# A change to a kernel

A Trainium2 kernel in raw Bass. Each change is traced through the code before it is run; then its result is given, and at the end why.

## The inputs

From the reference program:

~~~python
D_MODEL = 1024
BATCH = 1
SEQ = 256
DEPTH = 2
N_MEM = 256
HEAD_DIM = 64
N_MEM_HEADS = 4
MEM_WIDTH = N_MEM_HEADS * HEAD_DIM
CONV_WIDTH = D_MODEL - MEM_WIDTH
CONV_K = 3
N_Q_HEADS = CONV_WIDTH // HEAD_DIM
N_KV_HEADS = 4
GROUP = N_Q_HEADS // N_KV_HEADS
Q_WIDTH = N_Q_HEADS * HEAD_DIM
KV_WIDTH = N_KV_HEADS * HEAD_DIM
A_PROJ = 3 * CONV_WIDTH + MEM_WIDTH
B_PROJ = Q_WIDTH + MEM_WIDTH
WINDOW = 128
BLOCK = 128
REL_BUCKETS = 32
REL_MAX_DIST = 128
D_FF = ((8 * D_MODEL + 3 * 256 - 1) // (3 * 256)) * 256
N_A = DEPTH // 2
N_B = DEPTH - N_A
EPS = 1e-5
N_MIXERS = 2
N_ML_LAYERS = (DEPTH + 1) // 2
N_NSA_LAYERS = DEPTH // 2
RMS_EPS = 1e-6
LN_EPS = 1e-6
NEG_INF = -1e30
ML_INNER = 2 * D_MODEL
ML_HEADS = 4
ML_DH = ML_INNER // ML_HEADS
ML_CONV = 4
ML_QKV_BLK = 4
ML_NBLK = ML_INNER // ML_QKV_BLK
ML_CHUNK = 64
NSA_HEADS = 16
NSA_GROUPS = 4
NSA_HPG = NSA_HEADS // NSA_GROUPS
NSA_DK = 64
NSA_DV = 64
NSA_INNER = NSA_HEADS * NSA_DV
ROPE_DIM = NSA_DK // 4
def setup_inputs(seed=0):
    out = dict(first_inputs(seed))
    for name, value in second_inputs(seed + 1).items():
        if name != "x":
            out[name + "_2"] = value
    return out
def setup_inputs(seed=0):
    import zlib
    import numpy as np
    out = dict(_drawn_inputs(seed))
    spreads = {}
    factors = {'kv_norm': 3.934,
     'b_sinks': 6.75,
     'mem_norm': 7.967,
     'ml_conv_b_2': 3.077,
     'ml_ln_w_2': 5.395,
     'ml_skip_2': 8.0,
     'nsa_norm_2': 8.0,
     'nsa_b_gate_2': 8.0,
     'nsa_cmp_pe_2': 4.659,
     'final_norm_2': 2.957}
    for name, (base, spread) in spreads.items():
        noise = np.random.default_rng([zlib.crc32(name.encode()), seed]).standard_normal(out[name].shape)
        drawn = base * np.exp(spread * noise) if base else spread * noise
        out[name] = __import__('jax').numpy.asarray(drawn.astype(out[name].dtype))
    for name, factor in factors.items():
        out[name] = (out[name] * factor).astype(out[name].dtype)
    return out
~~~

## The kernel

This version passes the check below. Parts that the changes do not touch are left out, as marked.

~~~python
from contextlib import ExitStack
import numpy as np
import concourse.bass as bass
from concourse import mybir
F32 = mybir.dt.float32
F32R = mybir.dt.float32r
ALU = mybir.AluOpType
ACT = mybir.ActivationFunctionType
AX_X = mybir.AxisListType.X
P = 128
T = 256
D = 1024
KC = D // P
# ... lines 14 to 21 left out
ML_HEADS = 4
ML_CH = 16
ML_SCALE = 512 ** -0.5
NCMP = 15
# ... lines 26 to 39 left out
        self.u, self.n, self.bank, self.free = u, n, bank, free
_units = 0
_chunks = []
def _plan(entries, banks):
    global _units
    out = {}
    for i, e in enumerate(entries):
# ... lines 47 to 50 left out
        bank = banks[len(out) % len(banks)] if isinstance(banks, list) else banks(e)
# ... lines 52 to 71 left out
FG = FC // 2
# ... lines 73 to 85 left out
Z_EARLY = (ML_CH - 2, ML_CH - 1)
Z_LATE = ML_CH - 2
def _ml_bank(e):
# ... lines 89 to 96 stand in the diff
PN = _plan(N_PRE, lambda e: N_BANKS[N_PRE.index(e)])
# ... lines 98 to 105 stand in the diff
Y_FFN0 = 8
Y_B = Y_FFN0 + FG
Y_FFN1 = Y_B + 8
Y_ML = Y_FFN1 + FG
Y_N = Y_ML + ML_CH
# ... lines 111 to 114 left out
BY_HALF = ((0, 0), (1, 0), (0, 1), (1, 1))
# ... lines 116 to 129 left out
def build(nc, xT, x_d, memT, mem_d, stream, cols_d, ident_d, causal_d, bias_d, swamask_d, rope_d, sel_d, bd_d, mlw_d,
          gsel_d, gatew_d, w1_d, w2_d, rows_d, out):
    with ExitStack() as ctx:
        def sem(name):
            return ctx.enter_context(nc.semaphore(name))
# ... lines 135 to 137 left out
        def region(nbytes):
            at = top[0]
            top[0] += (nbytes + 31) // 32 * 32
            assert top[0] <= room, (top[0], room)
            return at
        def place(name, at, shape, dt=F32):
            return nc.alloc_sbuf_tensor_at(name, shape, dt, offset=base + at)
        def own(name, shape, dt=F32):
            n = int(np.prod(shape[1:])) * 4
            return place(name, region(n), shape, dt)
# ... lines 148 to 152 left out
        hxa = place("hxa", hxa_at, [P, KC, 2, T], F32R)
# ... lines 154 to 160 left out
        Rm = place("Rm", rm_at, [P, T])
        partner = place("partner", rm_at, [P, T])
        std_at = region(T * 4)
        cols = own("cols", [P, NCOLS])
        ident = own("ident", [P, P])
# ... lines 166 to 172 stand in the diff
        gain2 = own("gain2", [P, KC])
        mcol = own("mcol", [P, 8])
        mssq, mstd, mrt = mcol[:, 0:2], mcol[:, 2:4], mcol[:, 4:6]
        ssq = own("ssq", [P, 8, 2])
        std2 = own("std2", [P, 8, 2])
# ... lines 178 to 180 left out
        diag = own("diag", [P, 2, P])
        nmax = own("nmax", [P, 2, 6])
        sums = own("sums", [P, 3, 6])
        coef = own("coef", [P, 3, 6])
        esink = own("esink", [P, 2, 4])
# ... lines 186 to 198 stand in the diff
        hxb = place("hxb", C, [P, KC, 2, T], F32R)
# ... lines 200 to 205 stand in the diff
        mv = place("mv", E + 4096, [P, 2, 2, T])
        kb = place("kb", E + 8192, [P, 2, T])
        vb = place("vb", E + 10240, [P, 2, T])
        cu = place("cu", E + 8192, [P, T + 2])
        t_u = place("t_u", E + 9248, [P, T])
# ... lines 211 to 233 left out
        mbd = place("mbd", A + 8192, [P, ML_CH, P])
        bdv = place("bdv", F, [P, ML_CH, P])
        xpad = place("xpad", F + 8192, [P, 4, T + 3])
        gsel = place("gsel", F + 12352, [P, 36])
        cacc = place("cacc", C + 16384, [P, T])
# ... lines 239 to 245 stand in the diff
        g_e = place("g_e", A + 3072, [4, T])
# ... lines 247 to 265 stand in the diff
        h1t = place("h1t", E + 10240, [P, P])
        zs = place("zs", F + 8192, [P, 8, T])
        nq = place("nq", Dr, [P, 8, T])
        nqr = place("nqr", Dr + 8192, [P, 8, T])
        kk = place("kk", E, [P, 4, T])
# ... lines 271 to 289 left out
        ps = ctx.enter_context(nc.psum_tensor("ps", [P, 8, 512], F32))
        def col(name, i=0, n=1, rows=slice(0, P)):
            if name == "final1*ml":
                return gain2[:, i:i + 1]
            a = COLS[name][0] + i
            return cols[rows, a:a + n]
# ... lines 296 to 301 left out
        wh_ready, wl_ready, unit_done, proj_taken = (
# ... lines 303 to 308 left out
        x_turned, ssq_ready, std2_ready, rt2_ready, diag_ready, rrow_made, rrow_ready, x1_ready, out_ready, half_ready, xo_made, last_ready = (
            sem(n) for n in ("x_turned", "ssq_ready", "std2_ready", "rt2_ready", "diag_ready", "rrow_made",
                             "rrow_ready", "x1_ready", "out_ready", "half_ready", "xo_made", "last_ready"))
        xg_ready, ms_ready = sem("xg_ready"), sem("ms_ready")
        hi_ready, lo_ready = sem("hi_ready"), sem("lo_ready")
        swamask_landed = sem("swamask_landed")
        silu_ready, prod_ready, yhi_ready, y_ready, acc_done = (
            sem(n) for n in ("silu_ready", "prod_ready", "yhi_ready", "y_ready", "acc_done"))
        gu_copied, gu_taken, gate_ready, gate_scaled, h_ready = (
            sem(n) for n in ("gu_copied", "gu_taken", "gate_ready", "gate_scaled", "h_ready"))
        scores_ready, rowmax_ready, exp_ready, probs_ready, nsinks_ready = (
            sem(n) for n in ("scores_ready", "rowmax_ready", "exp_ready", "probs_ready", "nsinks_ready"))
        turned, pT_copied, pair_out = (sem(n) for n in ("turned", "pT_copied", "pair_out"))
        conv_ready, xconv_ready, qk_ready, qk_copied, v_done, vmean_ready, skip_ready, mbd_ready, gw8_ready, gw8_zeroed = (
            sem(n) for n in ("conv_ready", "xconv_ready", "qk_ready", "qk_copied", "v_done", "vmean_ready",
# ... lines 324 to 338 stand in the diff
            sem(n) for n in ("n_scored", "n_max", "n_cmax", "n_exp", "n_cexp", "n_coef", "n_sel", "n_win", "n_cmp",
                             "n_turned", "n_copied", "n_out", "n_zeroed"))
        glog_done, glog_copied, glog_turned, glog_ready, gexp_ready = (
            sem(n) for n in ("glog_done", "glog_copied", "glog_turned", "glog_ready", "gexp_ready"))
        blk_ready, h1_sum, h1_silu, h1_turned, h1_ready, cmp_sum, cmp_ready = (
# ... lines 344 to 351 stand in the diff
            return zlo[:, c, :] if c < 8 else zhi[:, c - 8, :]
# ... lines 353 to 360 left out
        class Chain:
            def __init__(self, eng, s):
                self.eng, self.sem, self.n = eng, s, 0
# ... lines 364 to 420 left out
        def _(pe):
            def weights(u):
                pe.wait_ge(wl_ready, u + 1)
# ... lines 424 to 432 left out
            def project_part(s, bank, hx, k0, k1, first=None):
                for k in range(k0, k1):
                    if first is not None:
                        pe.wait_ge(lo_ready, first + k + 1)
                    mm = three(ps[:, bank, 0:T], s % RING, slice(k * P, k * P + P), hx,
                               (slice(None), k, 0), (slice(None), k, 1), start=(k == 0), stop=(k == KC - 1))
                return mm
# ... lines 440 to 462 left out
            def accumulate(u, s, yk, first, last, order=BY_HALF, done=True):
                weights(u)
                for t, half in order:
                    tok = slice(t * P, t * P + P)
                    o = ps[:, 2 * t + half, :]
                    wc = slice(512 * half, 512 * half + 512)
                    pe.matmul(o, y[:, yk, 0, tok], wh[:, s % RING, wc], start=first, stop=False,
                              skip_group_check=True)
                    pe.matmul(o, y[:, yk, 1, tok], wh[:, s % RING, wc], start=False, stop=False,
                              skip_group_check=True)
                    mm = pe.matmul(o, y[:, yk, 0, tok], wl[:, s % RING, wc], start=False, stop=last,
                                   skip_group_check=True)
                    if last and (t, half) != (1, 1):
                        mm.then_inc(acc_done, 1)
                if done:
                    mm.then_inc(unit_done, 1)
# ... lines 479 to 604 left out
            def ffn(plan, f, rnd, y0, hs, row):
# ... lines 606 to 611 left out
                def group(g, i=None):
                    def at(n, per):
# ... lines 614 to 703 left out
            for c in range(ML_CH + 3):
# ... lines 705 to 715 left out
                if c == 3:
                    pe.wait_ge(proj_taken, PM["z", Z_EARLY[1]].n + 1)
                if c >= 3:
                    chunk(c - 3)
            def ml_scores(h):
                pe.wait_ge(qk_copied, 4 * h + 4)
                if h >= 2:
                    pe.wait_ge(ml_weighed, h - 1)
# ... lines 724 to 728 left out
                                   start=(c == 0), stop=(c == 3))
# ... lines 730 to 741 stand in the diff
            pe.wait_ge(gsel_landed, 16)
            pe.matmul(ps[0:36, 3, 0:T], gsel[:], gq[:], start=True, stop=True).then_inc(gsum_ready, 1)
# ... lines 744 to 781 stand in the diff
                        pe.wait_ge(ml_weighed, 3)
                    project(PM["z", c], hxa)
            def ml_out(a, b):
                for c in range(a, b):
                    pe.wait_ge(y_ready, Y_ML + c + 1)
                    u = PM_OUT["out", c]
                    accumulate(u, u, c % 4, c == 0, c == ML_CH - 1)
            ml_rows(0)
# ... lines 790 to 820 stand in the diff
                for t in range(16):
                    for kv in range(2):
                        at = (16 * kv + t) * 4 * NCMP
                        mm = pe.matmul(ps[HD * kv:HD * kv + HD, 1, 0:P], blocks64[:, at:at + HD], w1[:, kv, t, :],
# ... lines 825 to 919 left out
            def n_values(p):
# ... lines 921 to 926 left out
                for step in range(6):
                    for h in range(2):
# ... lines 929 to 932 left out
                        v, moving, at = ((vs[:, 0, gc], pt[:, 0:T], 0), (vs[:, 1, gc], pt[:, T:384], P),
# ... lines 934 to 1001 left out
        def _(act):
# ... lines 1003 to 1008 left out
            def ahead(u):
                if u + AHEAD < UNITS:
                    split(u + AHEAD)
# ... lines 1012 to 1030 left out
            def root_table():
                act.activation(warm, eps[:, 0:1], ACT.Sqrt)
# ... lines 1033 to 1244 left out
            for c in range(ML_CH + 3):
                if c < ML_CH:
                    if c == 0:
# ... lines 1248 to 1251 left out
                        for t in range(2):
                            e = act.activation(std2[:, Q_ML, t:t + 1], ssq[:, Q_ML, t:t + 1], ACT.Sqrt,
                                               bias=eps[:, 1:2], scale=ms[:, t:t + 1])
# ... lines 1255 to 1274 left out
                if c >= 3:
                    b = c - 3
                    act.wait_ge(qk_ready, b + 1)
                    act.activation(mq[:, b, :], ps[:, b % 2, 0:T], ACT.Copy).then_inc(qk_copied, 1)
# ... lines 1279 to 1287 stand in the diff
            act.activation(gq[:], ps[:, 3, 0:T], ACT.Copy).then_inc(gq_copied, 1)
            for c in range(2):
                act.wait_ge(proj_taken, PM["z", c].n + 1)
                act.activation(z_of(c), z_of(c), ACT.Silu).then_inc(silu_ready, 1)
# ... lines 1292 to 1304 stand in the diff
                for c in range(a, b):
                    ahead(PM["z", c].u)
            def gate_silu(a, b):
                for c in range(a, b):
                    act.wait_ge(proj_taken, PM["z", c].n + 1)
# ... lines 1310 to 1350 stand in the diff
            square_sums(Q_NSA, 4)
            root2(Q_NSA, 1)
            for j, e in enumerate(N_PRE):
# ... lines 1354 to 1357 left out
                if j == 9:
                    act.wait_ge(glog_done, 1)
                    act.activation(glog[:], ps[0:48, 4, T:2 * T], ACT.Copy).then_inc(glog_copied, 1)
                if j == 11:
                    act.wait_ge(glog_ready, 1)
                    act.activation(gates[:], gates[:], ACT.Exp, scale=-1.0).then_inc(gexp_ready, 1)
            def n_exps(t):
# ... lines 1365 to 1367 left out
                for st in range(2):
                    o = slice(st * P, st * P + P + st * P)
                    for b in range(2):
                        e = act.activation(nprob[:, t % 3, 384 * b + o.start:384 * b + o.stop],
                                           ps[:, 2 * (t % 2) + b, o], ACT.Exp, scale=-1.0,
                                           bias=nmax[:, t % 2, 2 * b + st:2 * b + st + 1],
                                           accum_out=sums2[:, t // 2 % 2, 4 * (t % 2) + 2 * b + st:
# ... lines 1375 to 1448 left out
            act.activation(std2[:, Q_FINAL2, 0:1], ssq[:, Q_FINAL2, 0:1], ACT.Sqrt, bias=eps[:, 1:2],
                           scale=1.0 / D).then_inc(std2_ready, 1)
# ... lines 1451 to 1456 left out
            act.activation(std2[:, Q_FINAL2, 1:2], ssq[:, Q_FINAL2, 1:2], ACT.Sqrt, bias=ms[:, 1:2],
                           scale=1.0 / D).then_inc(std2_ready, 1)
# ... lines 1459 to 1464 left out
        def _(dve):
            link = Chain(dve, dve_chain)
# ... lines 1467 to 1470 left out
            def ahead(u):
                if u + AHEAD < UNITS:
                    low(u + AHEAD, u + AHEAD + 1)
# ... lines 1474 to 1510 left out
            def take(c, dst, r, scale=None):
                take_from(c.u, c.bank, dst, r, scale)
# ... lines 1513 to 1587 left out
            def ffn(plan, f, q, y0, rnd, u_last, gain, stage, row, between, later=None):
# ... lines 1589 to 1592 left out
                def group(g, i=None):
                    def at(n, per):
# ... lines 1595 to 1714 left out
                    take_a(e)
# ... lines 1716 to 1721 stand in the diff
            ffn(PF0, 0, Q_FFN0, Y_FFN0, 0, PA_OUT["out", 7], "ffn0", 2, ROW_F0, gate_weights)
# ... lines 1723 to 1796 left out
            ahead(PF1["out", FC - 1])
# ... lines 1798 to 1805 stand in the diff
            for c in range(ML_CH + 4):
                if c < ML_CH:
                    xp = xpad[:, c % 4, :]
                    ch = PM["x", c]
# ... lines 1810 to 1849 left out
                if ML_CH < c <= ML_CH + 2:
                    take(PM["z", c - ML_CH - 1], z_of(c - ML_CH - 1), Rm)
            dve.wait_ge(gsum_ready, 1)
            dve.tensor_scalar(g_i[:], ps[0:4, 3, 0:T], col("bif", rows=slice(0, 4)), None, ALU.add)
# ... lines 1854 to 1871 stand in the diff
                w = h_w[:, h % 2, :]
                dve.tensor_scalar(w[:, 0:T], ps[:, 2, 0:T], gcol[:, 0, h:h + 1], 0.0, ALU.add, ALU.min)
                dve.tensor_scalar(w[:, T:T + P], ps[:, 2, P:T], gcol[:, 1, h:h + 1], 0.0, ALU.add, ALU.min)\
                    .then_inc(ml_log_decayed, 1)
            def weigh(h):
                dve.wait_ge(ml_masked, h + 1)
                dve.wait_ge(ml_scored, h + 1)
                dve.scalar_tensor_tensor(out=h_s[:, h % 2, :], in0=ps[:, h % 2, 0:384], scalar=ML_SCALE,
                                         in1=h_w[:, h % 2, 0:384], op0=ALU.mult, op1=ALU.mult).then_inc(ml_weighed, 1)
            def gate_chunks(a, b):
                for c in range(a, b):
                    ahead(PM["z", c].u)
# ... lines 1884 to 1978 stand in the diff
            ahead(PM_OUT["out", ML_CH - 1])
            def rotate():
# ... lines 1981 to 1984 left out
                dve.tensor_tensor(kk[:], kk[:], p4, ALU.add).then_inc(q_roped, 4)
                dve.tensor_tensor(nqr[:, 7, :], nqr[:, 7, :], rope[:, 1, :], ALU.mult)
                link(dve.tensor_tensor(nqr[:, 0, :], nq[:, 0, :], rope[:, 0, :], ALU.mult))
                dve.tensor_tensor(nqr[:, 0, :], nqr[:, 0, :], nqr[:, 7, :], ALU.add).then_inc(q_roped, 1)
# ... lines 1989 to 2034 left out
            def n_maxima(t):
# ... lines 2036 to 2044 left out
                for b in range(2):
                    for st in range(2):
                        sa = ps[:, 2 * (t % 2) + b, st * P:st * P + P + st * P]
                        e = dve.tensor_tensor_reduce(out=sa, in0=sa, in1=causal[:, P - st * P:2 * P], scale=-1.0,
                                                     scalar=-NEG, op0=ALU.add, op1=ALU.min,
                                                     accum_out=nmax[:, t % 2, 2 * b + st:2 * b + st + 1])
# ... lines 2051 to 2156 left out
            def add(p):
# ... lines 2158 to 2175 left out
            for half in range(2):
# ... lines 2177 to 2180 left out
                if half == 0:
                    dve.wait_ge(ssq_ready, 2 * Q_FINAL2 + 2)
                    dve.tensor_scalar(ms[:, 1:2], ms[:, 0:1], 1.0 / D, EPS2, ALU.mult, ALU.add).then_inc(half_ready, 1)
            invert_token(1)
            dve.wait_ge(xo_made, 2)
            dve.tensor_scalar(xo[:, 0:640], xo[:, 0:640], rt2[:, Q_FINAL2, 1:2], None, ALU.mult).then_inc(out_ready, 1)
# ... lines 2187 to 2193 stand in the diff
            pool.dma_start(swamask[:], swamask_d).then_inc(swamask_landed, 16)
            pool.wait_ge(swamask_landed, 16)
            for h in range(12):
                pool.wait_ge(unit_done, PF0["gu", 0, 0] + 8 + 4 * h)
                pool.dma_start(biasm[:, h, :], bias_d[:, h, :]).then_inc(bias_landed, 16)
                pool.wait_ge(bias_landed, 16 * (h + 1))
                nc.gpsimd.tensor_tensor(biasm[:, h, :], biasm[:, h, :], swamask[:], ALU.add).then_inc(bias_ready, 1)
            pool.wait_ge(x_ready, 12)
            pool.dma_start(grow1[:], rows_d[0]).then_inc(grow1_landed, 16)
# ... lines 2203 to 2222 stand in the diff
            pool.dma_start(grow2[:], rows_d[1]).then_inc(grow2_landed, 16)
            def blocks(kv, kc):
# ... lines 2225 to 2321 left out
def lay_out(a):
# ... lines 2323 to 2327 left out
    def col(v):
        return np.asarray(v).reshape(-1, P).T
# ... lines 2330 to 2362 left out
    bias = np.asarray(a["rel_bias"])[bucket].transpose(0, 2, 1)
    inv = f(500000.0) ** (-np.arange(0, 16, 2, dtype=f) / f(16))
    ang = np.arange(T, dtype=f)[:, None] * inv[None, :].astype(f)
    rope = np.zeros((P, 2, T), f)
    rope[:, 0] = 1
    for b in (0, HD):
        for e in range(8):
# ... lines 2370 to 2376 stand in the diff
    w = np.asarray(a["ml_w_v_2"])[0].reshape(ML_CH, 32, 4, 4)
# ... lines 2378 to 2384 left out
    own = np.repeat(np.repeat(np.eye(32, dtype=f), 4, 0), 4, 1)
# ... lines 2386 to 2416 left out
~~~

## The check

Each version is built for the chip and then run in the instruction-level simulator with its race detector on. The run must end, and the outputs must be finite and agree with the reference within bounds. A version can fail by a data race, a semaphore race, a deadlock, NaN or inf, wrong values, a read of memory that it has not written, or a refusal by the build. The simulator fills memory that was never written with NaN and refuses most reads of bytes that still belong to an earlier tile.

## Change 1, to the kernel above

~~~diff
--- before.py
+++ after.py
@@ -89,8 +89,7 @@
     kind, c = e
     if kind == "x":
         return 4 + c % 3
-    return ({Z_EARLY[0]: 3, Z_EARLY[1]: 7, Z_LATE - 2: 0, Z_LATE - 1: 5}.get(c)
-            if c >= Z_LATE - 2 else 5 + c if c < 2 else 4 if c == 3 else (5, 3)[c % 2])
+    return {0: 5, 1: 6, 2: 5, Z_LATE - 2: 0, Z_EARLY[0]: 3, Z_EARLY[1]: 7}.get(c, (3, 4)[c % 2])
 PM = _plan([("x", c) for c in range(3)] + [("z", c) for c in Z_EARLY] + [("x", c) for c in range(3, ML_CH)]
            + [("z", c) for c in range(Z_LATE)], _ml_bank)
 PM_OUT = _plan([("out", c) for c in range(ML_CH)], [])
@@ -98,8 +97,9 @@
 PN.update(_plan(_flat(N_FILL), lambda e: 6 if e == ("z", 0) else 7))
 PN_OUT = _plan(OUT_ORDER, [])
 UNITS = _units
-Z_BEFORE = [(4, 5), (6, 8), (9, 10), (11, 14)]
+Z_BEFORE = [(4, 5), (6, 8), (9, 10), (11, 12)]
 Z_BEHIND = [(5, 6), (8, 9), (10, 11), (14, 14)]
+Z_LAST = (12, 14)
 PAIRS = [("mem", 0, c) for c in range(2)] + [("swa", 0, c) for c in range(6)] + [("mem", 1, c) for c in range(2)]
 PAIRS_A, PAIRS_B = (0, 2), (2, 10)
 Y_A_SLOTS = [0, 1, 2, 3, 4, 6, 5, 7]
@@ -166,7 +166,7 @@
         ones = own("ones", [P, P])
         causal = own("causal", [P, 2 * P])
         rope = own("rope", [P, 2, T])
-        sel4 = own("sel4", [36, 4, P])
+        sel4 = own("sel4", [P, 4, P], F32R)
         w2 = own("w2", [P, 2, HD])
         eps = own("eps", [P, 4])
         warm = eps[:, 3:4]
@@ -186,13 +186,15 @@
         gates = own("gates", [P, 2, 48])
         gcol = own("gcol", [P, 2, 4])
         vmean = own("vmean", [P, 2])
+        emcol = own("emcol", [P, 2, 4])
+        hcol = own("hcol", [P, ML_HEADS, 5, 2])
         gwh = own("gwh", [P, KC, 48], F32R)
         gwl = own("gwl", [P, KC, 48], F32R)
         A = region(16384)
         B = region(16384)
         C = region(17792)
         Dr = region(16384)
-        E = region(16384)
+        E = region(16512)
         F = region(12 * 384 * 4)
         y = place("y", A, [P, 8, 2, T], F32R)
         ajunk = place("ajunk", A, [P, D])
@@ -200,6 +202,7 @@
         mem = place("mem", Dr + 8192, [P, KC, T])
         hxm = place("hxm", B, [P, KC, 2, T], F32R)
         gatew = place("gatew", E + 13824, [P, KC, 48])
+        sel_raw = place("sel_raw", E + 8192, [P, 4, P])
         memx = place("memx", C, [P, 2, D])
         qm = place("qm", Dr, [P, 8, T])
         mk = place("mk", E, [P, 2, 2, T])
@@ -239,7 +242,7 @@
         xconv = place("xconv", B, [P, ML_CH, T])
         mq = place("mq", C, [P, ML_CH, T])
         skipx = place("skipx", Dr, [P, ML_CH, T])
-        mvt = place("mvt", E, [P, 2, ML_CH * P])
+        mvt = place("mvt", E, [P, 2, ML_HEADS, 516])
         g_f = place("g_f", A, [4, T])
         g_i = place("g_i", A + 1024, [4, T])
         g_n = place("g_n", A + 2048, [4, T])
@@ -247,19 +250,15 @@
         g_F = place("g_F", A + 4096, [4, T])
         g_g = place("g_g", A + 5120, [4, T])
         g_M = place("g_M", A + 6144, [4, T])
-        g_em = place("g_em", A + 7168, [36, T])
+        gt = place("gt", A + 7168, [36, T])
         h_s = place("h_s", A + 8192, [P, 2, 384])
-        h_em = place("h_em", A + 8192 + 3072, [P, 2, T])
-        h_r = place("h_r", A + 8192 + 5120, [P, T])
-        h_a = place("h_a", A + 8192 + 6144, [P, T])
-        h_t = place("h_t", A + 8192 + 7168, [P, T])
-        h_sq = place("h_sq", F, [P, 4, T])
+        mrow = place("mrow", A + 8192 + 3072, [P, T], F32R)
+        h_n = place("h_n", F, [P, 2, 512])
         h_w = place("h_w", F + 4096, [P, 2, 512])
         zlo = place("zlo", xsq_at, [P, 8, T])
         zhi = place("zhi", F + 8192, [P, 8, T])
         zpre = place("zpre", F + 16384, [P, 2, T])
         gq = place("gq", A, [P, T])
-        h_p = place("h_p", std_at, [P, T])
         w1 = place("w1", B, [P, 2, 16, P])
         blocks64 = place("blocks64", F, [P, 32 * 4 * NCMP + 4])
         blk = blocks64[:, 0:32 * 4 * NCMP].rearrange("p (v t g c) -> p v t g c", v=2, t=16, g=4)
@@ -324,15 +323,15 @@
                              "skip_ready", "mbd_ready", "gw8_ready", "gw8_zeroed"))
         gsel_landed = sem("gsel_landed")
         gq_copied = sem("gq_copied")
-        gsum_ready, g_negabs, g_ln, g_ready, g_m, g_em_ready, g_turned, gcol_ready = (
-            sem(n) for n in ("gsum_ready", "g_negabs", "g_ln", "g_ready", "g_m", "g_em_ready", "g_turned",
-                             "gcol_ready"))
-        ml_scored, ml_rows_made, ml_rows_copied, ml_log_decayed, ml_decayed, ml_masked, ml_weighed, v_centred = (
-            sem(n) for n in ("ml_scored", "ml_rows_made", "ml_rows_copied", "ml_log_decayed", "ml_decayed",
-                             "ml_masked", "ml_weighed", "v_centred"))
-        ml_summed, ml_den_ready, ml_squared, ml_parted, ml_part_copied, ml_sq_summed, ml_var_ready, ml_std_ready, ml_normed, ml_done = (
-            sem(n) for n in ("ml_summed", "ml_den_ready", "ml_squared", "ml_parted", "ml_part_copied", "ml_sq_summed", "ml_var_ready",
-                             "ml_std_ready", "ml_normed", "ml_done"))
+        gsum_ready, g_negabs, g_ln, g_ready, g_m, em_ready, g_turned, gcol_ready, ones_set = (
+            sem(n) for n in ("gsum_ready", "g_negabs", "g_ln", "g_ready", "g_m", "em_ready", "g_turned",
+                             "gcol_ready", "ones_set"))
+        ml_scored, ml_rows_made, ml_log_decayed, ml_decayed, ml_masked, ml_weighed, v_centred = (
+            sem(n) for n in ("ml_scored", "ml_rows_made", "ml_log_decayed", "ml_decayed", "ml_masked", "ml_weighed",
+                             "v_centred"))
+        ml_summed, ml_squared, ml_var_ready, ml_std_ready, ml_coef_ready, ml_first_scaled, ml_second_scaled, ml_turned, ml_done = (
+            sem(n) for n in ("ml_summed", "ml_squared", "ml_var_ready", "ml_std_ready", "ml_coef_ready",
+                             "ml_first_scaled", "ml_second_scaled", "ml_turned", "ml_done"))
         partners_zeroed, k_partners, q_partner, q_cos, q_sin, q_roped = (
             sem(n) for n in ("partners_zeroed", "k_partners", "q_partner", "q_cos", "q_sin", "q_roped"))
         n_scored, n_max, n_cmax, n_exp, n_cexp, n_coef, n_sel, n_win, n_cmp, n_turned, n_copied, n_out, n_zeroed = (
@@ -344,8 +343,16 @@
             sem(n) for n in ("blk_ready", "h1_sum", "h1_silu", "h1_turned", "h1_ready", "cmp_sum", "cmp_ready"))
         z_tanh, z_silu, cs_made = (sem(n) for n in ("z_tanh", "z_silu", "cs_made"))
         dve_chain, act_chain, out_stored = sem("dve_chain"), sem("act_chain"), sem("out_stored")
-        def em_of(h):
-            return ps[:, (7, 3)[h], 0:T] if h < 2 else ps[:, 4, T:2 * T]
+        def head_sums(t):
+            if t == 0:
+                return ps[:, 5:7, 0:T]
+            return ps[:].rearrange("p b c -> p (b c)")[:, 6 * 512 + T:7 * 512 + T].rearrange("p (f c) -> p f c", f=2)
+        def by_halves(tile):
+            return tile.rearrange("p (f c) -> p f c", f=2)
+        def head_values(st, h):
+            return mvt[:, st, h, :].rearrange("p (f c) -> p f c", f=2)[:, :, 0:T]
+        def turned_chunk(c):
+            return ps[:, (5, 7)[c // 2], c % 2 * T:c % 2 * T + T]
         def z_of(c):
             if c < 2:
                 return zpre[:, c, :]
@@ -730,12 +737,8 @@
                 mm.then_inc(ml_scored, 1)
             def ml_rows(h):
                 if h >= 1:
-                    pe.wait_ge(ml_rows_copied, h)
                     pe.wait_ge(ml_log_decayed, h)
-                if h >= 2:
-                    pe.wait_ge(ml_var_ready, h - 1)
-                pe.matmul(ps[:, 2, 0:T], sel4[0:4, h, :], g_M[:], start=True, stop=True)
-                pe.matmul(em_of(h), sel4[32:36, h, :], g_em[32:36, :], start=True, stop=True).then_inc(ml_rows_made, 1)
+                pe.matmul(ps[:, 2, 0:T], sel4[:, h, :], mrow[:], start=True, stop=True).then_inc(ml_rows_made, 1)
             pe.wait_ge(qk_copied, ML_CH)
             ml_scores(0)
             pe.wait_ge(gq_copied, 1)
@@ -744,38 +747,36 @@
             ml_scores(1)
             project(PM["z", 2], hxa)
             project(PM["z", 3], hxa)
+            pe.wait_ge(v_centred, ML_HEADS)
             pe.wait_ge(g_ready, 1)
             for st in range(2):
-                mm = pe.transpose(ps[:, 3, T + 4 * st:T + 4 * st + 4], g_g[0:4, st * P:st * P + P], ident[0:4, 0:4])
+                mm = pe.transpose(ps[:, 2, T + 36 * st:T + 36 * st + 36], gt[:, st * P:st * P + P], ident[0:36, 0:36])
             mm.then_inc(g_turned, 1)
-            pe.wait_ge(v_centred, ML_HEADS)
-            pe.wait_ge(g_em_ready, 1)
+            pe.wait_ge(g_m, 1)
             def ml_values(h):
                 pe.wait_ge(ml_weighed, h + 1)
-                pe.wait_ge(v_centred, h + 1)
-                if 1 <= h < ML_HEADS - 1:
-                    pe.wait_ge(ml_rows_copied, h + 2)
-                if h >= 1:
-                    pe.wait_ge(ml_normed, h)
+                if h == 0:
+                    pe.wait_ge(ones_set, 1)
+                else:
+                    pe.wait_ge(ml_done, 4 * h)
                 s = h_s[:, h % 2, :]
-                pe.matmul(ps[:, 4, 0:T], ones[:], s[:, 0:T], start=True, stop=False)
-                pe.matmul(ps[:, 4, P:T], ones[:], s[:, T:T + P], start=False, stop=True)
+                first, second = mvt[:, 0, h, :], mvt[:, 1, h, :]
+                pe.matmul(ps[:, 5, 0:T + 2], s[:, 0:P], first[:, 0:T + 2], start=True, stop=True)
+                pe.matmul(ps[:, 6, 0:T], s[:, 0:P], first[:, T + 2:2 * T + 2], start=True, stop=True)\
+                    .then_inc(ml_summed, 1)
+                pe.matmul(ps[:, 7, 0:T + 2], s[:, P:T], first[:, 0:T + 2], start=True, stop=False)
+                pe.matmul(ps[:, 7, 0:T + 2], s[:, T:T + P], second[:, 0:T + 2], start=False, stop=True)
+                pe.matmul(ps[:, 6, T:2 * T], s[:, P:T], first[:, T + 2:2 * T + 2], start=True, stop=False)
+                pe.matmul(ps[:, 6, T:2 * T], s[:, T:T + P], second[:, T + 2:2 * T + 2], start=False, stop=True)\
+                    .then_inc(ml_summed, 1)
+            def ml_turn(h):
+                pe.wait_ge(ml_first_scaled, h + 1)
+                pe.wait_ge(ml_second_scaled, h + 1)
                 for c in range(4):
-                    o = 6 + c // 2
-                    a = c % 2 * T
-                    v = slice((4 * h + c) * P, (4 * h + c) * P + P)
-                    pe.matmul(ps[:, o, a:a + T], mvt[:, 0, v], s[:, 0:T], start=True, stop=False)
-                    mm = pe.matmul(ps[:, o, a + P:a + T], mvt[:, 1, v], s[:, T:T + P], start=False, stop=True)
-                mm.then_inc(ml_summed, 1)
-            def ml_part(h):
-                pe.wait_ge(ml_den_ready, h + 1)
-                pe.wait_ge(ml_squared, h + 1)
-                for c in range(4):
-                    mm = pe.matmul(ps[32 * c:32 * c + 32, 4, T:2 * T], ones[:, 0:32], h_sq[:, c, :], start=True, stop=True)
-                mm.then_inc(ml_parted, 1)
-            def ml_var(h):
-                pe.wait_ge(ml_part_copied, h + 1)
-                pe.matmul(ps[:, 4, T:2 * T], ones[:], h_p[:], start=True, stop=True).then_inc(ml_sq_summed, 1)
+                    for t in range(2):
+                        at = (c if t == 0 else (c + 2) % 4) * P
+                        mm = pe.transpose(turned_chunk(c)[:, t * P:t * P + P], h_n[:, t, at:at + P], ident[:])
+                mm.then_inc(ml_turned, 1)
             def gate_chunks(a, b):
                 for c in range(a, b):
                     if c == Z_LATE - 2:
@@ -790,31 +791,22 @@
             for h in range(ML_HEADS):
                 if 0 < h < ML_HEADS - 1:
                     ml_scores(h + 1)
+                    ml_turn(h - 1)
                 if h == 0:
                     gate_chunks(*Z_BEFORE[h])
                 if h + 1 < ML_HEADS:
                     ml_rows(h + 1)
                 if h >= 1:
                     gate_chunks(*Z_BEFORE[h])
+                if h == ML_HEADS - 1:
+                    ml_turn(h - 1)
+                    gate_chunks(*Z_LAST)
                 ml_values(h)
-                if h < ML_HEADS - 1:
-                    z = PM["z", Z_BEHIND[h][0]]
-                    pe.wait_ge(proj_taken, z.free)
-                    if h == 0:
-                        pe.wait_ge(ml_rows_copied, 2)
-                    weights(z.u)
-                    project_part(z.u, z.bank, hxa, 0, 5)
-                    ml_part(h)
-                    project_part(z.u, z.bank, hxa, 5, KC).then_inc(unit_done, 1)
-                else:
-                    u = PM_OUT["out", 0]
-                    pe.wait_ge(proj_taken, PM["z", Z_LATE - 1].n + 1)
-                    pe.wait_ge(y_ready, Y_ML + 1)
-                    accumulate(u, u, 0, True, False, [(0, 0), (0, 1)], False)
-                    ml_part(h)
-                    accumulate(u, u, 0, True, False, [(1, 0), (1, 1)])
-                ml_var(h)
-            ml_out(1, ML_CH)
+                gate_chunks(*Z_BEHIND[h])
+            pe.wait_ge(proj_taken, PM["z", Z_LATE - 2].n + 1)
+            ml_out(0, 2)
+            ml_turn(ML_HEADS - 1)
+            ml_out(2, ML_CH)
             def compress():
                 pe.wait_ge(w1_landed, 16)
                 pe.wait_ge(blk_ready, 4)
@@ -1279,9 +1271,8 @@
                     if b % 4 == 3:
                         act.wait_ge(v_done, b + 1)
                         for st in range(2):
-                            act.activation(mvt[:, st, 512 * (b // 4):512 * (b // 4) + 512], ps[:, (2, 7)[st], :],
-                                           ACT.Copy, scale=-1.0 / 512, accum_out=vmean[:, st:st + 1])\
-                                .then_inc(vmean_ready, 1)
+                            act.activation(head_values(st, b // 4), by_halves(ps[:, (2, 7)[st], :]), ACT.Copy,
+                                           scale=-1.0 / 512, accum_out=vmean[:, st:st + 1]).then_inc(vmean_ready, 1)
                     act.activation(skipx[:, b, :], xconv[:, b, :], ACT.Copy, scale=col("skip", b))\
                         .then_inc(skip_ready, 1)
             act.wait_ge(v_done, ML_CH)
@@ -1292,13 +1283,12 @@
             act.wait_ge(g_negabs, 1)
             link(act.activation(g_e[:], g_n[:], ACT.Exp))
             act.activation(g_e[:], g_e[:], ACT.Ln, bias=eps[0:4, 2:3]).then_inc(g_ln, 1)
-            act.wait_ge(g_m, 1)
-            act.activation(g_em[32:36, :], g_n[:], ACT.Exp, scale=-1.0).then_inc(g_em_ready, 1)
+            act.wait_ge(g_turned, 1)
+            act.activation(emcol[:], ps[:, 2, T:T + 72].rearrange("p (s h) -> p s h", s=2)[:, :, 32:36], ACT.Exp,
+                           scale=-1.0).then_inc(em_ready, 1)
             ahead(PM["z", 2].u)
             ahead(PM["z", 3].u)
             def decays(h):
-                act.wait_ge(ml_rows_made, h + 1)
-                act.activation(h_em[:, h % 2, :], em_of(h), ACT.Copy).then_inc(ml_rows_copied, 1)
                 act.wait_ge(ml_log_decayed, h + 1)
                 act.activation(h_w[:, h % 2, 0:384], h_w[:, h % 2, 0:384], ACT.Exp).then_inc(ml_decayed, 1)
             def gate_chunks(a, b):
@@ -1310,41 +1300,50 @@
                     act.activation(z_of(c), z_of(c), ACT.Silu).then_inc(silu_ready, 1)
             def gate_high(c):
                 high(z_of(c), c % 4, M_ML + c)
+            def squares(h):
+                if h >= 1:
+                    act.wait_ge(ml_turned, h)
+                for t in range(2):
+                    act.wait_ge(ml_summed, 2 * h + t + 1)
+                    act.activation(by_halves(h_n[:, t, :]), head_sums(t), ACT.Square,
+                                   accum_out=hcol[:, h, 0, t:t + 1]).then_inc(ml_squared, 1)
+            def scale_first(h):
+                act.wait_ge(ml_var_ready, h + 1)
+                act.activation(hcol[:, h, 3, :], hcol[:, h, 2, :], ACT.Sqrt, bias=eps[:, 1:2]).then_inc(ml_std_ready, 1)
+                act.wait_ge(ml_coef_ready, h + 1)
+                act.activation(by_halves(h_n[:, 0, :]), head_sums(0), ACT.Copy, scale=hcol[:, h, 4, 0:1])\
+                    .then_inc(ml_first_scaled, 1)
             decays(0)
-            for h in range(ML_HEADS):
+            for h in range(ML_HEADS - 1):
                 if h == 0:
                     gate_chunks(*Z_BEFORE[h])
-                if h + 1 < ML_HEADS:
-                    decays(h + 1)
+                decays(h + 1)
                 if h >= 1:
                     gate_chunks(*Z_BEFORE[h])
                 if h == 1:
                     for c in range(2):
                         gate_high(c)
-                act.wait_ge(ml_summed, h + 1)
-                if h >= 1:
-                    act.wait_ge(ml_done, h)
-                for b in range(2):
-                    e = act.activation(h_sq[:, 2 * b:2 * b + 2, :], ps[:, 6 + b, :], ACT.Square)
-                e.then_inc(ml_squared, 1)
+                root_table()
+                squares(h)
                 gate_chunks(*Z_BEHIND[h])
-                if h == ML_HEADS - 1:
-                    gate_silu(2, 4)
-                act.wait_ge(ml_parted, h + 1)
-                act.activation(h_p[:], ps[:, 4, T:2 * T], ACT.Copy).then_inc(ml_part_copied, 1)
-                if h == ML_HEADS - 1:
-                    ahead(PM_OUT["out", 0])
-                    for c in range(1, 6):
-                        gate_silu(3 * c + (c == 1), min(3 * c + 3, ML_CH))
-                        gate_high(c + 1)
-                        if c < 5:
-                            ahead(PM_OUT["out", c])
-                act.wait_ge(ml_var_ready, h + 1)
-                act.activation(h_t[:], h_t[:], ACT.Sqrt, bias=eps[:, 1:2]).then_inc(ml_std_ready, 1)
-            ahead(PM_OUT["out", 5])
-            for c in range(6, ML_CH):
-                if c + 1 < ML_CH:
-                    gate_high(c + 1)
+                scale_first(h)
+            ahead(PM["z", 11].u)
+            gate_silu(2, 5)
+            ahead(PM["z", 12].u)
+            gate_silu(5, 9)
+            gate_high(2)
+            ahead(PM["z", 13].u)
+            gate_silu(9, ML_CH)
+            gate_high(3)
+            root_table()
+            squares(ML_HEADS - 1)
+            ahead(PM_OUT["out", 0])
+            scale_first(ML_HEADS - 1)
+            ahead(PM_OUT["out", 1])
+            for c in range(4, ML_CH):
+                ahead(PM_OUT["out", c - 2])
+                gate_high(c)
+            for c in range(ML_CH - 2, ML_CH):
                 ahead(PM_OUT["out", c])
             root_table()
             highs(hxa, "nsa", 7, 4, TURNED)
@@ -1716,6 +1715,7 @@
             attend(*PAIRS_A, PA, A_FILL, take_a, PA_OUT)
             def gate_weights():
                 dve.wait_ge(consts_landed, 16 * 5)
+                dve.tensor_copy(sel4[:], sel_raw[:])
                 link(dve.tensor_copy(gwh[:], gatew[:]))
                 dve.tensor_tensor(gwl[:], gatew[:], gwh[:].bitcast(F32), ALU.subtract).then_inc(gw_ready, 1)
             dve.wait_ge(x_landed, 16)
@@ -1798,8 +1798,8 @@
             def centre(h):
                 for st in range(2):
                     dve.wait_ge(vmean_ready, 2 * h + st + 1)
-                    v = mvt[:, st, 512 * h:512 * h + 512]
-                    e = dve.tensor_scalar(v, ps[:, (2, 7)[st], :], vmean[:, st:st + 1], None, ALU.add)
+                    e = dve.tensor_scalar(head_values(st, h), by_halves(ps[:, (2, 7)[st], :]), vmean[:, st:st + 1],
+                                          None, ALU.add)
                 e.then_inc(v_centred, 1)
             for b in range(4):
                 dve.memset(xpad[:, b, 0:3], 0.0)
@@ -1854,18 +1854,22 @@
             link(dve.tensor_scalar(g_f[:], ps[32:36, 3, 0:T], col("bif", rows=slice(32, 36)), None, ALU.add))
             link(dve.tensor_scalar(g_n[:], g_f[:], -1.0, None, ALU.mult))
             dve.tensor_tensor(g_n[:], g_n[:], g_f[:], ALU.min).then_inc(g_negabs, 1)
+            dve.memset(mrow[:].bitcast(F32), 0.0)
+            link(dve.memset(gt[:], 0.0))
             dve.wait_ge(g_ln, 1)
             link(dve.tensor_scalar(g_n[:], g_f[:], 0.0, None, ALU.min))
             link(dve.memset(g_f[:], 1.0))
             link(dve.tensor_tensor(g_n[:], g_n[:], g_e[:], ALU.subtract))
             link(dve.tensor_tensor_scan(g_F[:], g_f[:], g_n[:], 0.0, ALU.mult, ALU.add))
-            dve.tensor_tensor(g_g[:], g_i[:], g_F[:], ALU.subtract).then_inc(g_ready, 1)
-            dve.wait_ge(g_ready, 1)
-            link(dve.tensor_tensor_scan(g_M[:], g_g[:], g_g[:], 0.0, ALU.max, ALU.max))
-            link(dve.tensor_tensor(g_n[:], g_F[:], g_M[:], ALU.add))
-            dve.tensor_scalar(g_M[:], g_M[:], -1.0, None, ALU.mult).then_inc(g_m, 1)
+            link(dve.tensor_tensor(gt[0:4, :], g_i[:], g_F[:], ALU.subtract))
+            link(dve.tensor_tensor_scan(g_M[:], gt[0:4, :], gt[0:4, :], 0.0, ALU.max, ALU.max))
+            dve.tensor_tensor(gt[32:36, :], g_F[:], g_M[:], ALU.add).then_inc(g_ready, 1)
+            link(dve.tensor_scalar(mrow[0:4, :], g_M[:], -1.0, None, ALU.mult))
+            dve.scalar_tensor_tensor(out=mrow[32:36, :], in0=g_M[:], scalar=-1.0, in1=mrow[0:4, :].bitcast(F32),
+                                     op0=ALU.mult, op1=ALU.subtract).then_inc(g_m, 1)
             dve.wait_ge(g_turned, 1)
-            dve.tensor_copy(gcol[:], ps[:, 3, T:T + 8].rearrange("p (s h) -> p s h", s=2)).then_inc(gcol_ready, 1)
+            dve.tensor_copy(gcol[:], ps[:, 2, T:T + 72].rearrange("p (s h) -> p s h", s=2)[:, :, 0:4])\
+                .then_inc(gcol_ready, 1)
             dve.wait_ge(gcol_ready, 1)
             def decays(h):
                 dve.wait_ge(ml_rows_made, h + 1)
@@ -1884,95 +1888,94 @@
                     take(PM["z", c], z_of(c), Rm)
             def gate(c):
                 dve.wait_ge(silu_ready, S_ML + c + 1)
-                if c % 4 == 0:
-                    dve.wait_ge(ml_done, c // 4 + 1)
+                dve.wait_ge(ml_done, c + 1)
                 dve.tensor_tensor(z_of(c), z_of(c), skipx[:, c, :], ALU.mult).then_inc(prod_ready, 1)
             def gate_low(c):
                 low_part(z_of(c), c % 4, Y_ML + c)
-            def gated(a, b):
-                for c in range(a, b):
-                    if c < ML_CH:
-                        gate(c)
-                    gate_low(c - 1)
-                    ahead(PM_OUT["out", c - 2])
+            def denominator(h):
+                dve.wait_ge(em_ready, 1)
+                dve.wait_ge(ml_summed, 2 * h + 2)
+                d, r = hcol[:, h, 2, :], hcol[:, h, 1, :]
+                sums_of = ps[:, 5:8:2, T]
+                link(dve.tensor_tensor(d, sums_of, emcol[:, :, h], ALU.max))
+                link(dve.scalar_tensor_tensor(out=d, in0=sums_of, scalar=-1.0, in1=d, op0=ALU.mult, op1=ALU.max))
+                link(dve.reciprocal(r, d))
+            def variance(h):
+                dve.wait_ge(ml_squared, 2 * h + 2)
+                r, v = hcol[:, h, 1, :], hcol[:, h, 2, :]
+                link(dve.scalar_tensor_tensor(out=v, in0=hcol[:, h, 0, :], scalar=1.0 / 512, in1=r, op0=ALU.mult,
+                                              op1=ALU.mult))
+                dve.tensor_tensor(v, v, r, ALU.mult).then_inc(ml_var_ready, 1)
+            def scale_second(h):
+                dve.wait_ge(ml_std_ready, h + 1)
+                k = hcol[:, h, 4, :]
+                link(dve.reciprocal(k, hcol[:, h, 3, :]))
+                dve.tensor_tensor(k, k, hcol[:, h, 1, :], ALU.mult).then_inc(ml_coef_ready, 1)
+                dve.wait_ge(ml_coef_ready, h + 1)
+                dve.tensor_scalar(by_halves(h_n[:, 1, :]), head_sums(1), hcol[:, h, 4, 1:2], None, ALU.mult)\
+                    .then_inc(ml_second_scaled, 1)
             def add_skip(h):
-                dve.wait_ge(ml_normed, h + 1)
+                dve.wait_ge(ml_turned, h + 1)
                 dve.wait_ge(skip_ready, ML_CH)
-                xc = skipx[:, 4 * h:4 * h + 4, :]
-                dve.tensor_tensor(xc, xc, h_sq[:], ALU.add).then_inc(ml_done, 1)
-            def denominator(h):
-                dve.wait_ge(ml_rows_copied, h + 1)
-                dve.wait_ge(ml_summed, h + 1)
-                link(dve.tensor_tensor(h_a[:], ps[:, 4, 0:T], h_em[:, h % 2, :], ALU.max))
-                e = dve.scalar_tensor_tensor(out=h_a[:], in0=ps[:, 4, 0:T], scalar=-1.0, in1=h_a[:],
-                                             op0=ALU.mult, op1=ALU.max)
-                e.then_inc(ml_den_ready, 1)
+                for c in range(4):
+                    xc = skipx[:, 4 * h + c, :]
+                    dve.scalar_tensor_tensor(out=xc, in0=turned_chunk(c), scalar=col("lnw", 4 * h + c), in1=xc,
+                                             op0=ALU.mult, op1=ALU.add).then_inc(ml_done, 1)
+            def behind(h, c):
+                denominator(h)
+                ahead(PM["z", c].u)
+                variance(h)
+                scale_second(h)
+                take(PM["z", c], z_of(c), Rm)
             take(PM["z", 2], z_of(2), Rm)
             decays(0)
             ahead(PM["z", 2].u)
             take(PM["z", 3], z_of(3), Rm)
             weigh(0)
             ahead(PM["z", 3].u)
-            for h in range(ML_HEADS):
-                if h == 0:
-                    gate_chunks(*Z_BEFORE[h])
-                if h + 1 < ML_HEADS:
-                    decays(h + 1)
-                if h == 2:
-                    denominator(h)
-                if 1 <= h < ML_HEADS - 1:
-                    gate_chunks(*Z_BEFORE[h])
-                if h == ML_HEADS - 1:
-                    z0 = Z_BEFORE[h][0]
-                    ahead(PM["z", z0].u)
-                if h == 1:
-                    gate(0)
-                    gate(1)
-                if h == 2:
-                    gate_low(0)
-                    gate_low(1)
-                if h + 1 < ML_HEADS:
-                    weigh(h + 1)
-                if h != 2:
-                    denominator(h)
-                if h == ML_HEADS - 1:
-                    ahead(PM["z", z0 + 1].u)
-                dve.wait_ge(ml_den_ready, h + 1)
-                link(dve.reciprocal(h_r[:], h_a[:]))
-                gate_chunks(*Z_BEHIND[h])
-                if h == ML_HEADS - 1:
-                    ahead(PM["z", z0 + 2].u)
-                    gate(2)
-                    gate(3)
-                    gate_low(2)
-                    ahead(PM_OUT["out", 0])
-                    ahead(PM_OUT["out", 1])
-                dve.wait_ge(ml_sq_summed, h + 1)
-                link(dve.scalar_tensor_tensor(out=h_t[:], in0=ps[:, 4, T:2 * T], scalar=1.0 / (32 * 512), in1=h_r[:],
-                                              op0=ALU.mult, op1=ALU.mult))
-                dve.tensor_tensor(h_t[:], h_t[:], h_r[:], ALU.mult).then_inc(ml_var_ready, 1)
-                if h == ML_HEADS - 1:
-                    gated(4, 8)
-                dve.wait_ge(ml_std_ready, h + 1)
-                link(dve.reciprocal(h_a[:], h_t[:]))
-                if h == ML_HEADS - 1:
-                    gated(8, 9)
-                link(dve.tensor_tensor(h_a[:], h_a[:], h_r[:], ALU.mult))
-                for c in range(4):
-                    if h == ML_HEADS - 1 and c == 2:
-                        gated(9, 11)
-                    e = dve.scalar_tensor_tensor(out=h_sq[:, c, :], in0=ps[:, 6 + c // 2, c % 2 * T:c % 2 * T + T],
-                                                 scalar=col("lnw", 4 * h + c), in1=h_a[:], op0=ALU.mult,
-                                                 op1=ALU.mult)
-                e.then_inc(ml_normed, 1)
-                if h == 2:
-                    for c in range(*Z_BEFORE[h + 1]):
-                        if c == Z_BEFORE[h + 1][1] - 1:
-                            add_skip(h)
-                        take(PM["z", c], z_of(c), Rm)
-            gated(11, 12)
-            add_skip(ML_HEADS - 1)
-            gated(12, ML_CH + 1)
+            gate_chunks(4, 5)
+            decays(1)
+            weigh(1)
+            behind(0, 5)
+            add_skip(0)
+            decays(2)
+            gate_chunks(6, 8)
+            gate(0)
+            gate(1)
+            weigh(2)
+            behind(1, 8)
+            add_skip(1)
+            decays(3)
+            gate_low(0)
+            gate_low(1)
+            gate_chunks(9, 10)
+            weigh(3)
+            behind(2, 10)
+            gate_chunks(11, 12)
+            add_skip(2)
+            gate(2)
+            gate_chunks(12, 13)
+            gate(3)
+            gate_low(2)
+            gate_chunks(13, 14)
+            gate_low(3)
+            gate(4)
+            gate(5)
+            denominator(3)
+            ahead(PM_OUT["out", 0])
+            variance(3)
+            gate(6)
+            scale_second(3)
+            gate(7)
+            ahead(PM_OUT["out", 1])
+            for c in range(4, ML_CH):
+                ahead(PM_OUT["out", c - 2])
+                gate_low(c)
+                if c == 6:
+                    add_skip(3)
+                if c + 4 < ML_CH:
+                    gate(c + 4)
+            ahead(PM_OUT["out", ML_CH - 2])
             dve.wait_ge(x1_ready, 2)
             residual(4, PM_OUT["out", ML_CH - 1])
             lows_turned(hxa, "nsa", 7, TURNED)
@@ -2187,7 +2190,7 @@
         @block.gpsimd
         def _(pool):
             pool.wait_ge(unit_done, PF0["gu", 0, 0])
-            for dst, src in ((causal[:], causal_d), (rope[:], rope_d), (sel4[:], sel_d),
+            for dst, src in ((causal[:], causal_d), (rope[:], rope_d), (sel_raw[:], sel_d),
                              (w2[:], w2_d), (gatew[:], gatew_d)):
                 pool.dma_start(dst, src).then_inc(consts_landed, 16)
             pool.wait_ge(lo_ready, 8)
@@ -2203,20 +2206,14 @@
             pool.dma_start(mlw[:], mlw_d).then_inc(mlw_landed, 16)
             pool.dma_start(bdv[:], bd_d).then_inc(bd_landed, 16)
             nc.gpsimd.memset(gw8[:], 0.0).then_inc(gw8_zeroed, 1)
+            nc.gpsimd.memset(mvt[:, :, :, T:T + 2], 1.0).then_inc(ones_set, 1)
             pool.wait_ge(ssq_ready, 2 * Q_ML + 2)
             pool.dma_start(gsel[:], gsel_d).then_inc(gsel_landed, 16)
-            def skip(h):
-                pool.wait_ge(skip_ready, ML_CH)
-                pool.wait_ge(ml_normed, h + 1)
-                xc = skipx[:, 4 * h:4 * h + 4, :]
-                nc.gpsimd.tensor_tensor(xc, xc, h_sq[:], ALU.add).then_inc(ml_done, 1)
             for h in range(ML_HEADS):
                 pool.wait_ge(ml_decayed, h + 1)
                 d = h_w[:, h % 2, :].rearrange("p (i c) -> p i c", c=T)[:, :, 0:P]
                 nc.gpsimd.affine_select(out=d, in_=d, compare_op=ALU.is_ge, fill=0.0, base=0,
                                         pattern=[[0, 2], [1, P]], channel_multiplier=-1).then_inc(ml_masked, 1)
-                if 1 <= h < ML_HEADS - 1:
-                    skip(h - 1)
             pool.wait_ge(prod_ready, M_N)
             pool.dma_start(w1[:], w1_d).then_inc(w1_landed, 16)
             pool.wait_ge(x_ready, 20)
@@ -2370,7 +2367,7 @@
             rope[b + e, 0] = rope[b + 8 + e, 0] = np.cos(ang[:, e])
             rope[b + e, 1] = -np.sin(ang[:, e])
             rope[b + 8 + e, 1] = np.sin(ang[:, e])
-    sel = np.zeros((36, 4, P), f)
+    sel = np.zeros((P, 4, P), f)
     for h in range(4):
         sel[h, h] = sel[32 + h, h] = 1
     bd = np.zeros((P, ML_CH, P), f)
~~~

### Trace

1. Hunks in order.
 - `_ml_bank`: z chunks are now in bank 5 (0, 2), 6 (1), 0 (12), 3 (14), 7 (15), else `(3, 4)[c % 2]`.
 - `Z_BEFORE`, `Z_LAST`: z12 and z13 follow z11.
 - SBUF: `sel4` becomes 128 partitions F32R. `emcol` and `hcol` are new. `E` grows to 16512. `sel_raw` is at E+8192, `mvt` is [P,2,4,516], `gt` is at A+7168, `mrow` at A+11264, `h_n` at F.
 - Semaphores: `ml_summed` now counts two per head, `ml_done` four. `em_ready`, `ones_set`, `ml_coef_ready`, `ml_first_scaled`, `ml_second_scaled` and `ml_turned` are new.
 - PE: rows from `mrow`; transposes of `gt` into bank 2; values with tokens on partitions in banks 5, 6, 7; `ml_turn` back into 5 and 7.
 - ACT: `emcol`, `squares`, `scale_first`. DVE: `denominator`, `variance`, `scale_second`, `add_skip`. Pool: ones memset, `skip` removed.
 - Host: `sel` has 128 rows.

2. Layout of `mvt`. Bytes: 2·4·516·4 = 16512, which is the new `E`. `head_values` splits 516 into two runs of 258 and takes 0:256 and 258:514. The ones go to 256:258. `first[:, 0:T + 2]` is the first half plus two ones, and `first[:, T + 2:2 * T + 2]` is 258:514. ACT and `centre` never touch 256:258, so the ones survive. PE waits `ones_set` before the first read. The memset's safety against earlier users of E depends partly on omitted lines; nothing printed contradicts it.

3. Does `head_sums(1)` match what PE writes? The flat range 6·512+256 to 7·512+256 is bank 6 columns 256:512, then bank 7 columns 0:256. PE puts the second half at `ps[:, 6, T:2 * T]` and the first half in bank 7, so the halves come swapped. `at = (c if t == 0 else (c + 2) % 4) * P` swaps them back. `ps[:, 5:8:2, T]` picks column 256 of banks 5 and 7, the denominators.

4. Gate rows. `gt` is zeroed through `link`, then rows 0:4 and 32:36 are written, then `g_ready`. The transpose of 36 rows gives 36 columns for each st, 72 in all. `emcol` takes 32:36 and `gcol` takes 0:4. `mrow` is zeroed on all partitions. Rows 0:4 hold the rounded -M and rows 32:36 the remainder, and `sel` sums them. `mrow` overlays `mbd`, whose matmuls precede `gsum_ready` on PE; PE completes matmuls in order. The y slots 0..3 end at A+8192, below `h_s` and `mrow`. `sel_raw` is written by one of the five DMAs, and `consts_landed, 16 * 5` covers it. What uses E+8192 during the first FFN is partly in omitted lines.

5. Is bank 2 safe after the transposes? PE runs `g_turned`, then `pe.wait_ge(g_m, 1)`, then `ml_rows(0)`, which writes `ps[:, 2, 0:T]`. For h = 0 there is no other wait. DVE raises `g_m` before its `gcol` read of `ps[:, 2, T:T + 72]`, and ACT's `emcol` read of the same columns waits only for `g_turned`. So neither read is ordered against the PE write. Bytes are disjoint, but bank and quadrants are equal. The Trainium skill, on PSUM, says two engines may not be in one bank and quadrant at once, whatever the columns. This stays open as a bank conflict.

6. Values, h = 0. PE writes bank 5, then bank 6 columns 0:256 with `.then_inc(ml_summed, 1)`. It goes on with bank 7 and then `ps[:, 6, T:2 * T]`. In `squares(0)` with t = 0, ACT waits `ml_summed` at 1 and reads `ps[:, 5:7, 0:T]`, banks 5 and 6. No wait stands on PE between the increment and the bank 6 write, so ACT's read of bank 6 and PE's write to bank 6 are unordered. The same happens with h = 1, 2, 3 at counts 3, 5, 7. For h = 3 the read can come later, since ACT works through many chunks first.

7. Further pairs. After `ml_coef_ready`, `scale_first` reads banks 5 and 6 on ACT, while `scale_second` reads banks 6 and 7 on DVE. Both start from the same increment. These are two reads of bank 6, which the Trainium skill also counts as collisions. `denominator` (banks 5, 7) beside `squares` is a similar pair.

8. Did the removed code guard by bank? `ml_part` waited for `ml_den_ready` before writing bank 4 T:2T, though DVE read 4 0:T and `ml_part` took only `h_sq`. `ml_values` waited `ml_rows_copied, h + 2` for the same kind of reason. Those waits protected banks, not bytes, and they are gone with no counterpart for bank 6 or bank 2.

9. `h_n` reuse. ACT squares into both halves and waits `ml_turned, h` first. DVE overwrites half 1 only after `ml_std_ready`, itself behind `ml_squared`. PE turns after both scaled counts. `turned_chunk` overwrites banks 5 and 7 after both scaled reads, and `ml_values(h)` waits `ml_done, 4 * h`. This closes.

10. Deadlock. h = 1: `scores(2)`, `turn(0)`, `rows(2)`, z6, z7, `values(1)`, z8. DVE: `behind(0, 5)`, `add_skip(0)`, `decays(2)`, takes of 6 and 7, `weigh(2)`, `behind(1, 8)`. The orders agree. Last head: z11, `turn(2)`, z12 (needs `ml_weighed` 3), z13, `values(3)` (needs `ml_done` 12). DVE takes 11, runs `add_skip(2)`, then takes 12 and 13. ACT's `gate_silu(9, ML_CH)` needs z13, which DVE takes before `gate_low(3)`. `gate_low(6)` needs out unit 2, which PE runs after `ml_turn(3)`; that needs `scale_second(3)`, earlier on DVE. `gate(12)` needs `ml_done` 13 and follows `add_skip(3)`. There is no cycle.

11. Output banks 0..3 start after z12 is taken, later on DVE than `weigh(3)` and the take of z10, so score banks 0 and 1, bank 2 and bank 3 are free.

12. Weighing. The arithmetic and wait order hold. The bank discipline does not: bank 2 is met first (step 5), then bank 6 (steps 6 and 7). The overlaps depend on timing, although the bank 6 reads on ACT and DVE leave from one semaphore. What remains uncertain is whether the check flags disjoint columns of one bank. The forecast is a PSUM bank conflict, first around bank 2 or bank 6.

Verdict before the run: it fails with a data race (chance of passing: 38 in 100).

### Result

The version failed with a data race.

~~~text
PsumBankConflict: PSUM bank conflict (core 0): DVE READ(ps) and the earlier PE WRITE(ps) both use PSUM bank 2, partitions 0-31, and nothing orders them: the earlier instruction is PE instruction #3962 and engine DVE is only synchronized with PE instructions through #3961.
Prior Instruction I-3838 :  PE Matmult wait:S[g_m]>=1 out=[dt.float32@ps_set+1024:[[4096, 128], [1, 256]]] in=[dt.float32r@mrow_140_set:[[256, 128], [1, 256]], dt.float32r@sel4_66_set:[[512, 128], [1, 128]]] start_tensor_calc=True stop_tensor_calc=True tile_size=(128, 128) tile_position=(0, 0)  update:S[ml_rows_made]++1
Current Instruction I-8657 : DVE TensorCopy wait:S[g_turned]>=1 out=[dt.float32@gcol_82_set:[[8, 128], [1, 8]]] in=[dt.float32@ps_set+1280:[[4096, 128], [36, 2], [1, 4]]]  update:S[gcol_ready]++1
~~~

## Trying a fix

Step 5 found this: PE #3962, the matmul waiting g_m, writes bank 2 while DVE's gcol copy, waiting g_turned, is unordered. Both copies must precede it and exclude each other. Steps 6 and 7 name the bank 5, 6 and 7 pairs mended likewise.

~~~diff
--- before.py
+++ after.py
@@ -754,4 +754,6 @@
             mm.then_inc(g_turned, 1)
             pe.wait_ge(g_m, 1)
+            pe.wait_ge(em_ready, 1)
+            pe.wait_ge(gcol_ready, 1)
             def ml_values(h):
                 pe.wait_ge(ml_weighed, h + 1)
@@ -1305,5 +1307,5 @@
                     act.wait_ge(ml_turned, h)
                 for t in range(2):
-                    act.wait_ge(ml_summed, 2 * h + t + 1)
+                    act.wait_ge(ml_summed, 2 * h + 2)
                     act.activation(by_halves(h_n[:, t, :]), head_sums(t), ACT.Square,
                                    accum_out=hcol[:, h, 0, t:t + 1]).then_inc(ml_squared, 1)
@@ -1869,4 +1871,5 @@
                                      op0=ALU.mult, op1=ALU.subtract).then_inc(g_m, 1)
             dve.wait_ge(g_turned, 1)
+            dve.wait_ge(em_ready, 1)
             dve.tensor_copy(gcol[:], ps[:, 2, T:T + 72].rearrange("p (s h) -> p s h", s=2)[:, :, 0:4])\
                 .then_inc(gcol_ready, 1)
@@ -1896,4 +1899,5 @@
                 dve.wait_ge(em_ready, 1)
                 dve.wait_ge(ml_summed, 2 * h + 2)
+                dve.wait_ge(ml_squared, 2 * h + 2)
                 d, r = hcol[:, h, 2, :], hcol[:, h, 1, :]
                 sums_of = ps[:, 5:8:2, T]
@@ -1913,4 +1917,5 @@
                 dve.tensor_tensor(k, k, hcol[:, h, 1, :], ALU.mult).then_inc(ml_coef_ready, 1)
                 dve.wait_ge(ml_coef_ready, h + 1)
+                dve.wait_ge(ml_first_scaled, h + 1)
                 dve.tensor_scalar(by_halves(h_n[:, 1, :]), head_sums(1), hcol[:, h, 4, 1:2], None, ALU.mult)\
                     .then_inc(ml_second_scaled, 1)
~~~

ACT's emcol copy, DVE's gcol copy and ml_rows(0) now follow one another in bank 2. In banks 5 to 7 the order is values, squares, denominator, scale_first, scale_second. Every added wait is on work that needs nothing later from the waiting engine, so no cycle appears. The remaining risk is a hidden fault elsewhere, such as the ones memset or sel_raw against earlier users of E in left-out lines, or wrong values. Chance of passing: 73 in 100.

The patched version passed the check.

The pass confirms that nothing the check tests is left unordered and that no added wait deadlocks; the patched version was not run on a chip. The patch cures the bank 2 fault. It gives up ACT's early squares of the first token half, and the overlap of `squares` with `denominator` and of the two scalings. The hunks for banks 5 to 7 were not run alone, so whether the check asks for them is unproven; the bank rule does. PE's wait for `em_ready` is implied by its wait for `gcol_ready`.

## Why change 1 failed

The deciding rule is the Trainium skill's, on PSUM: engines are kept apart by bank and quadrant, not by address, and disjoint columns do not help. Before the change DVE's `gcol` read was in bank 3. The next write there, `em_of(1)` in `ml_rows(1)`, waited for `ml_log_decayed`, which DVE raises after that read.

A chip would be at risk: a TensorE write meeting a VectorE read raises `PSUM_COLLISION` and mostly spoils the read. Whether these two would overlap in time on a chip was not tried.

The trace in hindsight. Step 5 decided it, and it also named ACT's `emcol` read. The result settles step 12's doubt, "whether the check flags disjoint columns of one bank": it does, for a write and a read.

The faults of steps 6 and 7 were not run alone. The patched version orders them too: `squares` waits for the second `ml_summed` of its head, `denominator` for `ml_squared`, and `scale_second` for `ml_first_scaled`. Whether the check would flag the pairs of two reads in step 7 stays open.

Step 11 holds: bank 2's last read, in `decays(3)`, comes before `weigh(3)` on DVE, and so before z12's take. Steps 2 and 4 rested partly on left-out lines; the patched version left those placements alone and passed.

To carry over. When small results are moved into unused columns of a PSUM bank, check that each reader on another engine is ordered against the next matmul into any column of that bank and quadrant. The same holds for any two engines' accesses to one bank and quadrant, two reads included. A semaphore that the reading engine raises before its read does not order that read.
